# A change to a kernel

A Trainium2 kernel in raw Bass. Each change is traced through the code before it is run; then its result is given, and at the end why.

## The inputs

From the reference program:

~~~python
D_MODEL = 1024
BATCH = 1
SEQ = 512
DEPTH = 2
SWA_Q_HEADS = 8
SWA_KV_HEADS = 2
SWA_HEAD_DIM = 64
WINDOW = 128
ROT_DIM = SWA_HEAD_DIM // 4
ROPE_THETA = 500000.0
GDN_HEADS = 4
GDN_HEAD_DIM = 128
CONV_K = 4
GDN_CHUNK = 64
RET_HEADS = 4
RET_QK_DIM = 256
RET_V_DIM = 512
RET_CHUNK = 128
XPOS_THETA = 10000.0
N_GROUPS = 4
EXPERTS_PER_GROUP = 8
N_EXPERTS = N_GROUPS * EXPERTS_PER_GROUP
TOP_K = 2
D_EXPERT = 512
MOE_BLOCK = 128
EPS = 1e-6
SWA_Q_W = SWA_Q_HEADS * SWA_HEAD_DIM
SWA_KV_W = SWA_KV_HEADS * SWA_HEAD_DIM
GDN_W = GDN_HEADS * GDN_HEAD_DIM
EVEN_SPLITS = (SWA_Q_W, SWA_KV_W, SWA_KV_W, 3 * GDN_W, GDN_W, GDN_HEADS, GDN_HEADS)
EVEN_IN = SWA_Q_W + 2 * SWA_KV_W + 4 * GDN_W + 2 * GDN_HEADS
EVEN_MIX = SWA_Q_W + GDN_W
RET_QK_W = RET_HEADS * RET_QK_DIM
RET_V_W = RET_HEADS * RET_V_DIM
ODD_SPLITS = (RET_QK_W, RET_QK_W, RET_V_W, RET_V_W)
ODD_IN = 2 * RET_QK_W + 2 * RET_V_W
ODD_MIX = RET_V_W
kernel_name = 'hybrid_swa_gdn_retention_hmoe'
def setup_inputs(seed: int = 0) -> dict:
    key = jax.random.key(seed)
    ks = jax.random.split(key, 24)
    f32 = jnp.float32
    n_even = (DEPTH + 1) // 2
    n_odd = DEPTH // 2
    def normal(k, shape, scale):
        return jax.random.normal(k, shape, f32) * scale
    def gain(k, shape):
        return 1.0 + 0.02 * jax.random.normal(k, shape, f32)
    dt = jnp.exp(jax.random.uniform(ks[5], (n_even, GDN_HEADS), f32, np.log(1e-3), np.log(1e-1)))
    return {
        'x': normal(ks[0], (BATCH, SEQ, D_MODEL), 1.0),
        'ln_mix_even': gain(ks[1], (n_even, D_MODEL)),
        'w_in_even': normal(ks[2], (n_even, D_MODEL, EVEN_IN), D_MODEL ** -0.5),
        'conv_w_even': normal(ks[3], (n_even, CONV_K, 3 * GDN_W), CONV_K ** -0.5),
        'a_log_even': jnp.log(jax.random.uniform(ks[4], (n_even, GDN_HEADS), f32, 1.0, 16.0)),
        'dt_bias_even': dt + jnp.log(-jnp.expm1(-dt)),
        'q_gain_even': gain(ks[6], (n_even, SWA_HEAD_DIM)),
        'k_gain_even': gain(ks[7], (n_even, SWA_HEAD_DIM)),
        'sinks_even': normal(ks[8], (n_even, SWA_Q_HEADS), 1.0),
        'gdn_gain_even': gain(ks[9], (n_even, GDN_HEAD_DIM)),
        'w_out_even': normal(ks[10], (n_even, EVEN_MIX, D_MODEL), EVEN_MIX ** -0.5),
        'ln_mix_odd': gain(ks[11], (n_odd, D_MODEL)),
        'w_in_odd': normal(ks[12], (n_odd, D_MODEL, ODD_IN), D_MODEL ** -0.5),
        'w_out_odd': normal(ks[13], (n_odd, ODD_MIX, D_MODEL), ODD_MIX ** -0.5),
        'ln_ffn': gain(ks[14], (DEPTH, D_MODEL)),
        'w_router_group': normal(ks[15], (DEPTH, D_MODEL, N_GROUPS), D_MODEL ** -0.5),
        'b_router_group': normal(ks[16], (DEPTH, N_GROUPS), 0.01),
        'w_router_expert': normal(ks[17], (DEPTH, D_MODEL, N_EXPERTS), D_MODEL ** -0.5),
        'b_router_expert': normal(ks[18], (DEPTH, N_EXPERTS), 0.01),
        'w_gate': normal(ks[19], (DEPTH, N_EXPERTS, D_MODEL, D_EXPERT), D_MODEL ** -0.5),
        'w_up': normal(ks[20], (DEPTH, N_EXPERTS, D_MODEL, D_EXPERT), D_MODEL ** -0.5),
        'w_down': normal(ks[21], (DEPTH, N_EXPERTS, D_EXPERT, D_MODEL), D_EXPERT ** -0.5),
    }
def setup_inputs(seed=0):
    import zlib
    import numpy as np
    out = dict(_drawn_inputs(seed))
    spreads = {}
    factors = {'k_gain_even': 2.751}
    for name, (base, spread) in spreads.items():
        noise = np.random.default_rng([zlib.crc32(name.encode()), seed]).standard_normal(out[name].shape)
        drawn = base * np.exp(spread * noise) if base else spread * noise
        out[name] = jnp.asarray(drawn.astype(out[name].dtype))
    for name, factor in factors.items():
        out[name] = (out[name] * factor).astype(out[name].dtype)
    return out
~~~

## The kernel

This version passes the check below. Parts that the changes do not touch are left out, as marked.

~~~python
from contextlib import ExitStack
import numpy as np
import concourse.bass as bass
from concourse import mybir
F32 = mybir.dt.float32
F32R = mybir.dt.float32r
I32 = mybir.dt.int32
ALU = mybir.AluOpType
ACT = mybir.ActivationFunctionType
AX = mybir.AxisListType.X
P = 128
D = 1024
# ... lines 13 to 70 left out
def program(nc, x, ln_mix_even, w_in_even, conv_w_even, a_log_even, dt_bias_even, q_gain_even, k_gain_even,
# ... lines 72 to 79 left out
    with ctx:
# ... lines 81 to 229 left out
        def norm_pool(pool, ph, step, tiles=range(NT)):
# ... lines 231 to 367 left out
            pe.wait_ge(sg("a_proj_out"), 8)
            for n in range(5):
                gproj_pe(pe, n)
            pe.wait_ge(sg("a_rope"), 1)
            pe.wait_ge(sg("d_conv_ready"), 1)
            for t in range(NT):
                b = PB[2 + t % 2]
                if t >= 2:
                    pe.wait_ge(sg("a_qt_out"), t - 1)
                for j in range(4):
                    pe.transpose(b[:, j * P:(j + 1) * P], QKv[:, t, j * P:(j + 1) * P], ident)
                pe.transpose(PB[6][:, t * P:(t + 1) * P], QKv[:, t, 512:640], ident).then_inc(sg("a_qt"), 1)
            for t in range(NT):
                if t == 0:
                    pe.wait_ge(sg("a_qt_out"), NT + 1)
                    pe.wait_ge(*g_stage("g_left"))
                lo = max(t - 1, 0) * P
                n = (t + 1) * P - lo
                if t:
                    pe.wait_ge(sg("a_masked"), 4 * t)
                for g in range(2):
                    for j in range(4):
                        h = 4 * g + j
                        mm = pe.matmul(PB[h // 2][:, (h % 2) * 256 + 256 - n:(h % 2) * 256 + 256], qT[64 * g:64 * g + 64, j, t * P:(t + 1) * P],
                                       kT[64 * g:64 * g + 64, lo:lo + n], start=True, stop=True)
                        if h % 2:
                            mm.then_inc(sg("a_scores"), 1)
                gproj_pe(pe, 5 + 3 * t)
                gproj_pe(pe, 6 + 3 * t)
                pe.wait_ge(sg("a_exp"), AH * (t + 1))
                for hp in range(4):
                    if hp == 1 or t + hp == 0:
                        g_left_bank(pe, 6 + 3 * t if hp else 2)
                    if hp >= 2:
                        pe.wait_ge(sg("a_pt_out"), 4 * t + hp - 1)
                    for h in (2 * hp, 2 * hp + 1):
                        for b in range(0 if t else 1, 2):
                            mm = pe.transpose(PB[4 + hp % 2][:, (h % 2) * 256 + b * P:(h % 2) * 256 + (b + 1) * P], SC[:, h, b * P:(b + 1) * P], ident)
                    mm.then_inc(sg("a_pt"), 1)
                for h in range(AH):
                    pe.wait_ge(sg("a_pt_out"), 4 * t + h // 2 + 1)
                    if t and h == 0:
                        pe.wait_ge(sg("a_y"), t)
                    for b in range(0 if t else 1, 2):
                        mm = pe.matmul(PB[6][:, h * 64:(h + 1) * 64], PT[:, h, b * P:(b + 1) * P],
                                       A1[:, t - 1 + b, 640 + 64 * (h // 4):704 + 64 * (h // 4)], start=(b == (0 if t else 1)), stop=(b == 1))
                mm.then_inc(sg("a_pv"), 1)
                gproj_pe(pe, 7 + 3 * t)
        def attn_act(act, step):
            for n in range(8):
                t = n % 4
                act.wait_ge(sg("a_proj"), n + 1)
                if n < 4:
                    act.copy(A1[:, t, 512:776], PB[4 + n % 4][:, 0:264]).then_inc(sg("a_proj_out"), 1)
                else:
                    act.copy(A1[:, t, 0:512].rearrange("p (j g d) -> p g j d", j=4, g=2),
                             PB[4 + n % 4][:, :].rearrange("p (g j d) -> p g j d", g=2, j=4)).then_inc(sg("a_proj_out"), 1)
                if n == 3:
                    for i in range(4):
                        split_gdn_act(act, i)
                    act.wait_ge(params_in, PARAMS)
                    act.wait_ge(*g_stage("g_pre"))
                    act.activation(g_e, g_abs, ACT.Exp, scale=-1.0)
                    act.activation(ea[:, 0:4], alog_b, ACT.Exp)
                    act.activation(beta.rearrange("p (t h) -> p t h", t=NT), A1[:, :, 772:776], ACT.Exp, scale=-1.0).then_inc(sg("g_by_act"), 1)
                    act.wait_ge(*g_stage("g_one"))
                    act.activation(g_sp, g_e, ACT.Ln).then_inc(sg("g_by_act"), 1)
            act.wait_ge(sg("a_proj_out"), 8)
            act.activation(sq_tmp, QKv, ACT.Square).then_inc(sg("a_sq"), 1)
            for n in range(5):
                gproj_act(act, n)
            for t in range(NT):
                act.wait_ge(sg("a_qt"), t + 1)
                act.copy(qT[:, :, t * P:(t + 1) * P], PB[2 + t % 2][:, :].rearrange("p (j q) -> p j q", j=4)).then_inc(sg("a_qt_out"), 1)
            act.copy(kT, PB[6][:, :]).then_inc(sg("a_qt_out"), 1)
            for n in range(3):
                gsilu_act(act, n)
            for t in range(NT):
                act.wait_ge(sg("a_max"), t + 1)
                w = slice(0, 256) if t else slice(P, 256)
# ... lines 448 to 461 stand in the diff
            pool.wait_ge(sg("a_sums"), 1)
            step.then(pool.tensor_scalar(a_rs, a_ss, 1.0 / ADH, EPS, ALU.mult, ALU.add))
            pool.tensor_tensor(a_rs, a_rs, mhalf[:, 0:40], ALU.pow).then_inc(sg("a_rstd"), 1)
        def attn_dve(dve, step):
            dve.wait_ge(params_in, PARAMS)
            dve.wait_ge(sg("a_proj_out"), 4)
            gv = lambda a: a.rearrange("p (t h) -> p t h", t=NT)
            bh = lambda a: a[:, None, :].to_broadcast([P, NT, 4])
            step.then(dve.tensor_tensor(gv(g_raw), A1[:, :, 768:772], bh(dtb_b), ALU.add))
            step.then(dve.tensor_scalar(g_val, g_raw, -1.0, None, ALU.mult))
            dve.tensor_tensor(g_abs, g_val, g_raw, ALU.max).then_inc(sg("g_by_dve"), 1)
            step.then(dve.tensor_scalar(g_raw, g_raw, 0.0, None, ALU.max))
            dve.wait_ge(*g_stage("g_exp"))
            dve.tensor_scalar(g_e, g_e, 1.0, None, ALU.add).then_inc(sg("g_by_dve"), 1)
            step.then(dve.tensor_scalar(beta, beta, 1.0, None, ALU.add))
            step.then(dve.reciprocal(beta, beta))
            dve.wait_ge(*g_stage("g_ln"))
            step.then(dve.tensor_tensor(g_raw, g_raw, g_sp, ALU.add))
            dve.scalar_tensor_tensor(gv(g_val), gv(g_raw), -1.0, bh(ea[:, 0:4]), ALU.mult, ALU.mult).then_inc(sg("g_by_dve"), 1)
            dve.wait_ge(sg("d_cw"), 1)
            dve.tensor_copy(cw, PB[2][:, 0:48]).then_inc(sg("d_conv_ready"), 1)
            dve.wait_ge(sg("d_conv_ready"), 1)
            dve.wait_ge(sg("a_proj"), 8)
            dve.memset(xc[:, :, 0:3], 0.0).then_inc(sg("d_conv_ready"), 1)
            dve.wait_ge(sg("a_sq"), 1)
            dve.tensor_reduce(a_ss.rearrange("p (t h) -> p t h", t=NT), sq_tmp.rearrange("p t (h d) -> p t h d", d=ADH), AX, ALU.add).then_inc(sg("a_sums"), 1)
            dve.wait_ge(sg("a_rstd"), 1)
            dve.wait_ge(sg("a_proj_out"), 8)
            for t in range(NT):
                v = QKv[:, t, :].rearrange("p (h d) -> p h d", d=ADH)
                step(dve.tensor_tensor(v, v, a_rs[:, t * 10:(t + 1) * 10, None].to_broadcast([P, AQK, ADH]), ALU.mult))
            step.wait()
            step.then(dve.tensor_tensor(QKv, QKv, qk_gain[:, None, :].to_broadcast([P, NT, 640]), ALU.mult))
            x1 = [QKv[:, t, :].rearrange("p (h d) -> p h d", d=ADH)[:, :, 0:8] for t in range(NT)]
            x2 = [QKv[:, t, :].rearrange("p (h d) -> p h d", d=ADH)[:, :, 8:16] for t in range(NT)]
            rot = [[rt[:, a, t * 80:(t + 1) * 80].rearrange("p (h d) -> p h d", d=8) for t in range(NT)] for a in range(4)]
            for t in range(NT):
                cs = const("rcos")[:, None, t * 8:(t + 1) * 8].to_broadcast([P, AQK, 8])
                sn = const("rsin")[:, None, t * 8:(t + 1) * 8].to_broadcast([P, AQK, 8])
                step(dve.tensor_tensor(rot[0][t], x1[t], cs, ALU.mult))
                step(dve.tensor_tensor(rot[1][t], x2[t], sn, ALU.mult))
                step(dve.tensor_tensor(rot[2][t], x2[t], cs, ALU.mult))
                step(dve.tensor_tensor(rot[3][t], x1[t], sn, ALU.mult))
            step.wait()
            for t in range(NT):
                step(dve.tensor_tensor(x1[t], rot[0][t], rot[1][t], ALU.subtract))
                step(dve.tensor_tensor(x2[t], rot[2][t], rot[3][t], ALU.add))
            step.wait()
            dve.tensor_copy(rt[:, 0, 0:1], rt[:, 0, 0:1]).then_inc(sg("a_rope"), 1)
            dve.wait_ge(sg("g_cum"), 1)
            step(dve.tensor_copy(G_col, PB[0][:, 0:16]))
            step(dve.tensor_copy(GL_col, PB[1][:, 0:16]))
            step.wait()
            dve.tensor_tensor(GL_col, GL_col, G_col, ALU.subtract).then_inc(sg("g_by_dve"), 1)
            for n in range(3):
                gconv_dve(dve, n, step)
            for t in range(NT):
                w = slice(0, 256) if t else slice(P, 256)
                n = 256 if t else P
                for b in range(4):
                    dve.wait_ge(sg("a_scores"), 4 * t + b + 1)
                    dve.scalar_tensor_tensor(SC[:, 2 * b:2 * b + 2, w], PB[b][:, :].rearrange("p (h n) -> p h n", h=2)[:, :, w], ADH ** -0.5,
                                             const("window")[:, None, w].to_broadcast([P, 2, n]), ALU.mult, ALU.add).then_inc(sg("a_masked"), 1)
                dve.wait_ge(sg("a_masked"), 4 * (t + 1))
                step.then(dve.tensor_reduce(a_max, SC[:, :, w], AX, ALU.max))
                step.then(dve.tensor_tensor(a_max, a_max, sink_b, ALU.max))
# ... lines 528 to 535 stand in the diff
                step.then(dve.reciprocal(a_rec, a_rec))
# ... lines 537 to 542 stand in the diff
        xc = r_(3 * 515).rearrange("p (s n) -> p s n", s=3)
        zs_at = lambda h: XN[:, :, 512 + h * GD:512 + (h + 1) * GD]
        def g_bank(n):
            return PB[(7, 5, 4, 7, 5)[n] if n < 5 else (7, 5, 7)[(n - 5) % 3]]
        def g_left_bank(eng, n):
            eng.wait_ge(*((sg("d_zs"), n // 4 + 1) if n % 4 == 3 else (sg("d_x"), 3 * (n // 4) + n % 4 + 1)))
        def gproj_pe(pe, n):
            if n >= 4 * GH:
                return
            h, s = n // 4, n % 4
            w = [a.rearrange("p (k s n) -> p k s n", k=KT, s=4)[:, :, s, :] for a in (WU0, ring_r[:, gdn_at[h] % RING, :])]
            pe.wait_ge(sg("e_lower"), E_GDN + n + 1)
            if n >= 3:
                g_left_bank(pe, max(m for m in range(n) if g_bank(m) is g_bank(n)))
            for k in range(KT):
                mm = split_mm(pe, g_bank(n)[:, :], [a[:, k, :] for a in w], (HTU0[:, k, :], HT_r[:, k, :]), k == 0, k == KT - 1)
            mm.then_inc(sg("d_z" if s == 3 else "d_proj"), 1)
        def gproj_act(act, n):
            if n >= 4 * GH:
                return
            h, s = n // 4, n % 4
            if s < 3:
                act.wait_ge(sg("d_proj"), 3 * h + s + 1)
                if n == 0:
                    act.wait_ge(sg("d_conv_ready"), 2)
                if h:
                    act.wait_ge(sg("d_conv"), 3 * (h - 1) + s + 1)
                act.copy(xc[:, s, 3:515], g_bank(n)[:, :]).then_inc(sg("d_x"), 1)
            else:
                act.wait_ge(sg("d_z"), h + 1)
                act.activation(zs_at(h), t4(g_bank(n)[:, :]), ACT.Silu).then_inc(sg("d_zs"), 1)
            split_gdn_act(act, n + 4)
        def gsilu_act(act, n):
            if n >= 4 * GH:
                return
            h, s = n // 4, n % 4
            if s < 3:
                act.wait_ge(sg("d_conv"), 3 * h + s + 1)
                act.activation(CV[h][:, s, :], CV[h][:, s, :], ACT.Silu).then_inc(sg("d_silu"), 1)
        def gconv_dve(dve, n, step):
            h, s = n // 4, n % 4
            if s == 3 or n >= 4 * GH:
                return
            o = CV[h][:, s, :]
            dve.wait_ge(sg("d_x"), 3 * h + s + 1)
            tap = lambda i: cw[:, i * 12 + 4 * s + h:i * 12 + 4 * s + h + 1]
            step.then(dve.tensor_scalar(o, xc[:, s, 0:512], tap(0), None, ALU.mult))
            for i in (1, 2):
                step.then(dve.scalar_tensor_tensor(o, xc[:, s, i:i + 512], tap(i), o, ALU.mult, ALU.add))
            dve.scalar_tensor_tensor(o, xc[:, s, 3:515], tap(3), o, ALU.mult, ALU.add).then_inc(sg("d_conv"), 1)
        s_.n = mixed
        hb_ = Carve(HT[:, :, :].rearrange("p k n -> p (k n)"), KT * SEQ)
        heads = []
        for u in range(2):
            def b512(u=u):
                return t4((hb_ if u and hb_.n + 512 <= hb_.size else s_)(512))
            w = dict(N1=b512(), nwT=b512(), e_dec=b512(), e_decT=b512(), eGB=b512(), Tm=b512(), TTm=b512(), Cm=b512(),
                     qd=b512(), kbg=b512(), kd=b512(), vb=b512(), og=b512(), VN=s_(128), St=s_(128),
                     n_ss=small(16), n_rs=small(16), o_ss=small(4), o_rs=small(4), bank=[PB[4 * u + i] for i in range(4)])
            heads.append(type("Head", (), w))
        pairs = [(2 * g, 2 * g + 1) for g in range(GH // 2)]
        def gb_bank(h):
            return heads[h % 2].bank[h // 2]
        def nth(h, n=0, of=1):
            return 2 * of * (h // 2) + 2 * n + h % 2 + 1
        def set_free(eng, h):
            if h < 2:
                eng.wait_ge(sg("a_y"), NT)
                eng.wait_ge(sg("d_z"), GH)
            else:
                eng.wait_ge(sg("d_v"), nth(h - 2, 2 * NT - 1, 2 * NT))
                eng.wait_ge(sg("d_o"), nth(h - 2, 2 * NT - 1, 2 * NT))
                eng.wait_ge(sg("d_oss"), nth(h - 2))
        def squares_at(h):
            H = heads[h % 2]
            return (H.N1, H.nwT) if h < 2 else (H.og, H.kd)
        def norm_col(h, s, t):
            return 8 * (h // 2) + 4 * s + t
        def gdn_norms_pe(pe):
            for h in range(GH):
# ... lines 623 to 1817 left out
~~~

## The check

Each version is built for the chip and then run in the instruction-level simulator with its race detector on. The run must end, and the outputs must be finite and agree with the reference within bounds. A version can fail by a data race, a semaphore race, a deadlock, NaN or inf, wrong values, a read of memory that it has not written, or a refusal by the build. The simulator fills memory that was never written with NaN and refuses most reads of bytes that still belong to an earlier tile.

## Change 1, to the kernel above

~~~diff
--- before.py
+++ after.py
@@ -448,14 +448,14 @@
                 for h in range(AH):
                     act.activation(SC[:, h, w], SC[:, h, w], ACT.Exp, bias=a_nmax[:, h:h + 1], accum_out=a_sum[:, h:h + 1]).then_inc(sg("a_exp"), 1)
                 act.activation(a_sink, a_sink, ACT.Exp).then_inc(sg("a_sinkexp"), 1)
-                gsilu_act(act, 4 + 3 * t)
                 gproj_act(act, 5 + 3 * t)
                 gproj_act(act, 6 + 3 * t)
-                gsilu_act(act, 5 + 3 * t)
                 for hp in range(4):
                     act.wait_ge(sg("a_pt"), 4 * t + hp + 1)
                     o = PT[:, 2 * hp:2 * hp + 2, w]
                     act.copy(o, PB[4 + hp % 2][:, :].rearrange("p (h n) -> p h n", h=2)[:, :, w]).then_inc(sg("a_pt_out"), 1)
+                gsilu_act(act, 4 + 3 * t)
+                gsilu_act(act, 5 + 3 * t)
                 gsilu_act(act, 6 + 3 * t)
                 gproj_act(act, 7 + 3 * t)
         def attn_pool(pool, step):
@@ -528,8 +528,6 @@
                 step(dve.tensor_tensor(a_sink, sink_b, a_max, ALU.subtract))
                 step.wait()
                 dve.tensor_scalar(a_nmax, a_max, -1.0, None, ALU.mult).then_inc(sg("a_max"), 1)
-                for n in range(3):
-                    gconv_dve(dve, 4 + 3 * t + n, step)
                 dve.wait_ge(sg("a_exp"), AH * (t + 1))
                 dve.wait_ge(sg("a_sinkexp"), t + 1)
                 step.then(dve.tensor_tensor(a_rec, a_sum, a_sink, ALU.add))
@@ -537,6 +535,8 @@
                 dve.wait_ge(sg("a_pv"), t + 1)
                 dve.tensor_tensor(XN[:, t, 0:512].rearrange("p (h d) -> p h d", h=AH), PB[6][:, :].rearrange("p (h d) -> p h d", h=AH),
                                   a_rec[:, :, None].to_broadcast([P, AH, ADH]), ALU.mult).then_inc(sg("a_y"), 1)
+                for n in range(0, 3):
+                    gconv_dve(dve, 4 + 3 * t + n, step)
         t4 = lambda a: a.rearrange("p (t n) -> p t n", t=NT)
         r_ = Carve(ring[:, 0:2, :].rearrange("p a n -> p (a n)"), 2 * SLOT)
         CV = [r_(3 * 512).rearrange("p (s n) -> p s n", s=3) for _ in range(GH)]
~~~

### Trace

1. Hunks in order.
 - ACT loop: `gsilu_act(act, 4 + 3 * t)` and `gsilu_act(act, 5 + 3 * t)` move below the four `a_pt` copies. They touch `CV`, `d_conv` and `d_silu`.
 - DVE loop, removal: the three `gconv_dve` calls leave the place after the `a_max` increment. They touch `xc`, `cw`, `CV`, `d_x` and `d_conv`.
 - DVE loop, insertion: the same three calls, n = 4+3t to 6+3t, go after the `a_y` increment. No shape, bank or index changes.

2. ACT move, t=0. Does any wait now point backwards? The order is exps, projections 5 and 6, four copies, silus 4, 5, 6, projection 7. The silus wait for `d_conv` 4, 5, 6. DVE reaches those convolutions after `dve.wait_ge(sg("a_pv"), t + 1)`. PE issues that PV group after `a_pt_out`, which ACT has incremented before its first silu. Left at its old place, silu 4 would have closed a cycle; at the new place the chain runs forward.

3. Convolution inputs. Trip 0 needs `d_x` 4, 5, 6: projection 4 precedes the loop, and 5 and 6 precede the copies. Trip 1 has n=7 (returns, s=3), 8 and 9: `d_x` 7 and 8, from trip 1 before the copies. Trip 2 has 10, 11 (returns) and 12: projection 10 ends ACT trip 1 and 12 is in trip 2. Trip 3 has 13, 14 and 15 (returns): projection 13 ends trip 2 and 14 is early in trip 3. Every needed increment precedes the silu that waits for the convolution.

4. Does a projection's `xc` reuse now wait for a convolution that is too late? `act.wait_ge(sg("d_conv"), 3 * (h - 1) + s + 1)` gives:
 - n=5, 6: counts 2, 3, from the three convolutions before the loop.
 - n=8, 9, 10 in trip 1: counts 4, 5, 6, all from DVE trip 0.
 - n=12, 13 in trip 2: counts 7, 8, from convolutions 8 and 9 of DVE trip 1.
 - n=14 in trip 3: count 9, from convolution 10 of DVE trip 2.
 No projection needs a convolution of its own trip, so the copies are reached. The same waits keep each `xc[:, s]` overwrite behind its reader.

5. PE bank waits. `g_bank` from n=5 repeats 7, 5, 7. Projection 8 on PE needs `d_zs` 2 from ACT projection 7, which now follows the late silus; those need DVE trip 0, which needs only PE trip 0. Projection 11 needs `d_x` 9 (ACT 10, end of trip 1). Projection 14 needs `d_x` 11 (ACT 13, end of trip 2). At the ends of PE trips, 7 needs ACT 5, 10 needs ACT 8 and 13 needs ACT 11, all ahead of their trip's copies. The `hp == 1` waits for 6, 9, 12 and 15 are likewise met before the copies. No cycle appears.

6. Waits leaving the old DVE place. After the `a_nmax` instruction, DVE goes straight to `a_exp`. ACT's exps wait for `a_max`, so that wait covers `a_nmax`; `a_sinkexp` covers `a_sink` before `a_rec` reads it. The convolution's `step.then` calls supplied no edge that these lack.

7. New DVE neighbours. The `XN` write reads `PB[6]` and `a_rec`; the convolution touches `xc`, `cw` and `CV`, so no bytes are shared. Inside a convolution each in-place tap is fenced by `step.then`, and the last one carries `d_conv`. The Trainium skill warns that same-engine read-after-write through SBUF needs a semaphore; the dependent taps have one, and the consumer silu waits for `d_conv`. Next trip's masks wait for `a_scores` and write `SC`, whose readers finished by `a_pv`.

8. `a_y` at 4 no longer implies convolutions 13 and 14 are done. `set_free` waits for `a_y` and `d_z`. Could a head buffer overlay `cw` or `xc`? `xc` is carved from `ring`, while the printed head buffers come from `s_` and `HT`. ACT's own queue passes silus 13 and 14, hence `d_conv` 11 and 12, before anything later. Where `cw` lies, and what pool or DMA code does after `a_y`, is left out; no printed line shows a clash.

9. Semaphore counts: `d_x`, `d_conv` and `d_silu` keep one incrementing engine each and the same order of n. The totals stay 12.

10. The riskiest access is ACT's overwrite of `xc` against the delayed convolution, closed by `act.wait_ge(sg("d_conv"), 3 * (h - 1) + s + 1)`. The weakened meaning of `a_y` leaves a small doubt. The arithmetic is unchanged, and a pass is forecast.

Verdict before the run: it passes the check (chance of passing: 91 in 100).

### Result

The version passed the check.

## Why change 1 passed

A near version deadlocked:

~~~text
DeadlockException: Deadlock detected!
simulate(): machine quiescent with 65 timeline(s) still parked — deadlock:
  core 0 I-2360: parked on SemWait { wait: SyncWait { sync_type: semaphore, id: 221, ant_name: Some("a_pv"), wait_mode: sem_ge_imm, wait_value: Some(1), wait_reg: None }, receive_overhead_ns: 7 }
  core 0 I-446: parked on SemWait { wait: SyncWait { sync_type: semaphore, id: 141, ant_name: Some("e_upper"), wait_mode: sem_ge_imm, wait_value: Some(15), wait_reg: None }, receive_overhead_ns: 35 }
[cut]
~~~

From that version to this one:

~~~diff
--- before.py
+++ after.py
@@ -449,12 +449,12 @@
                     act.activation(SC[:, h, w], SC[:, h, w], ACT.Exp, bias=a_nmax[:, h:h + 1], accum_out=a_sum[:, h:h + 1]).then_inc(sg("a_exp"), 1)
                 act.activation(a_sink, a_sink, ACT.Exp).then_inc(sg("a_sinkexp"), 1)
-                gsilu_act(act, 4 + 3 * t)
                 gproj_act(act, 5 + 3 * t)
                 gproj_act(act, 6 + 3 * t)
-                gsilu_act(act, 5 + 3 * t)
                 for hp in range(4):
                     act.wait_ge(sg("a_pt"), 4 * t + hp + 1)
                     o = PT[:, 2 * hp:2 * hp + 2, w]
                     act.copy(o, PB[4 + hp % 2][:, :].rearrange("p (h n) -> p h n", h=2)[:, :, w]).then_inc(sg("a_pt_out"), 1)
+                gsilu_act(act, 4 + 3 * t)
+                gsilu_act(act, 5 + 3 * t)
                 gsilu_act(act, 6 + 3 * t)
                 gproj_act(act, 7 + 3 * t)
~~~

The risk is a ring of waits through three engines. DVE now runs convolutions 4, 5 and 6 only after `dve.wait_ge(sg("a_pv"), t + 1)`. PE raises `a_pv` only after `pe.wait_ge(sg("a_pt_out"), 4 * t + h // 2 + 1)`, and ACT raises `a_pt_out` in its four copies. The copies must therefore come before any silu that waits for those convolutions.

This version places `gsilu_act(act, 4 + 3 * t)` and `gsilu_act(act, 5 + 3 * t)` after the copies, so the chain runs forward: copies, `a_pv`, convolutions, silus.

The near version left both silus ahead of the copies. In trip 0 silu 4 waits for `d_conv` 4, only three convolutions have run, and `a_pt_out` never rises. The message shows a wait for `a_pv` at 1, likely DVE's in trip 0; the park at `e_upper` 15 is likely downstream, in lines left out. The original kernel could keep the silus early because DVE ran the convolutions before its `a_exp` and `a_pv` waits.

The projections close no ring either: `act.wait_ge(sg("d_conv"), 3 * (h - 1) + s + 1)` asks in no trip for a convolution of that same trip. The deciding rule comes from the code: each engine queue stops at an unmet wait.

The trace in hindsight. Step 2 decided it: it followed silu 4 to `d_conv`, `a_pv` and `a_pt_out`, and said the old place would have closed a cycle, which the near run bears out. Steps 3 to 5 recount correctly, including counts 4, 5, 6 for projections 8, 9, 10 and count 9 for projection 14.

Step 8 rested on left-out lines, the place of `cw` and the readers after `a_y`; the pass settles that doubt for the simulator only, and a chip was not run.

To carry over. When a producer on one engine is moved behind a later wait, check every consumer on another engine that stands before the increments which that wait needs, and see that it moved behind them too.
